# Filler matmuls on the tensor engine at the boundaries between phases, paced by the residual-update semaphores

A Trainium2 kernel in raw Bass, reviewed for correctness before it was run.

## The reference

~~~python
import jax, jax.numpy as jnp
from jax import lax
import numpy as np
D_MODEL = 1024
BATCH = 1
SEQ = 256
DEPTH = 2
CHUNK = 64
PLE_DIM = 256
D_FF = 2752
EPS = 1e-6
N_EVEN = (DEPTH + 1) // 2
N_ODD = DEPTH // 2
GDN_HEADS = 4
GDN_DK = 128
GDN_DV = 128
GDN_CONV = 4
GDN_QK = GDN_HEADS * GDN_DK
GDN_VW = GDN_HEADS * GDN_DV
MLA_HEADS = 4
MLA_Q_LORA = 384
MLA_KV_LORA = 256
MLA_NOPE = 128
MLA_ROPE = 64
MLA_V = 128
MLA_QBLOCK = 128
ROPE_THETA = 10000.0
SWA_HEADS = 16
SWA_KV_HEADS = 4
SWA_HEAD_DIM = 64
SWA_WINDOW = 128
SWA_WIN_CHUNKS = SWA_WINDOW // CHUNK
SWA_QKV = (SWA_HEADS + 2 * SWA_KV_HEADS) * SWA_HEAD_DIM
IN0_SIZES = (GDN_QK, GDN_QK, GDN_VW, GDN_VW, GDN_HEADS, GDN_HEADS, MLA_Q_LORA, MLA_KV_LORA, MLA_ROPE)
IN0_WIDTH = sum(IN0_SIZES)
MIX0_WIDTH = GDN_VW + MLA_HEADS * MLA_V
kernel_name = 'hybrid_streaming_encoder_block'
def _rms(x):
    xf = x.astype(jnp.float32)
    return (xf * lax.rsqrt(jnp.mean(xf * xf, axis=-1, keepdims=True) + EPS)).astype(x.dtype)
def rmsnorm(x, w):
    return _rms(x) * w
def l2norm(x):
    xf = x.astype(jnp.float32)
    return xf * lax.rsqrt(jnp.sum(xf * xf, axis=-1, keepdims=True) + EPS)
def swiglu(x, w_gu, w_down):
    g, u = jnp.split(x @ w_gu, 2, axis=-1)
    return (jax.nn.silu(g) * u) @ w_down
def causal_dwconv(x, w):
    k_w, c = w.shape
    return lax.conv_general_dilated(x, w[:, None, :], window_strides=(1,), padding=[(k_w - 1, 0)],
                                    dimension_numbers=('NWC', 'WIO', 'NWC'), feature_group_count=c)
def rope(x, pos):
    half = x.shape[-1] // 2
    inv = ROPE_THETA ** (-jnp.arange(half, dtype=jnp.float32) / half)
    ang = pos.astype(jnp.float32)[:, None] * inv[None, :]
    cos, sin = jnp.cos(ang)[:, None, :], jnp.sin(ang)[:, None, :]
    xf = x.astype(jnp.float32)
    x1, x2 = xf[..., :half], xf[..., half:]
    return jnp.concatenate([x1 * cos - x2 * sin, x2 * cos + x1 * sin], axis=-1).astype(x.dtype)
def gated_delta_rule(q, k, v, g, beta):
    b_, s_, h_, dk = q.shape
    dv = v.shape[-1]
    n = s_ // CHUNK
    def blk(t):
        return jnp.moveaxis(t.reshape((b_, n, CHUNK, h_) + t.shape[3:]), 3, 1)
    q, k, v, g, beta = blk(q) * dk ** -0.5, blk(k), blk(v), blk(g), blk(beta)
    gc = jnp.cumsum(g, axis=-1)
    idx = jnp.arange(CHUNK)
    lower = idx[:, None] >= idx[None, :]
    strict = idx[:, None] > idx[None, :]
    decay = jnp.exp(jnp.where(lower, gc[..., :, None] - gc[..., None, :], -jnp.inf))
    kb = k * beta[..., None]
    l_mat = jnp.where(strict, jnp.einsum('bhncd,bhnjd->bhncj', kb, k) * decay, 0.0)
    rhs = jnp.concatenate([v * beta[..., None], kb * jnp.exp(gc)[..., None]], axis=-1)
    sol = lax.linalg.triangular_solve(l_mat + jnp.eye(CHUNK, dtype=l_mat.dtype), rhs,
                                      left_side=True, lower=True, unit_diagonal=True)
    u, w = sol[..., :dv], sol[..., dv:]
    attn = jnp.einsum('bhncd,bhnjd->bhncj', q, k) * decay
    g_last = gc[..., -1]
    q_dec = q * jnp.exp(gc)[..., None]
    k_dec = k * jnp.exp(g_last[..., None] - gc)[..., None]
    def step(state, xs):
        qd, kd, uu, ww, at, gl = xs
        v_new = uu - jnp.einsum('bhcd,bhde->bhce', ww, state)
        o = jnp.einsum('bhcd,bhde->bhce', qd, state) + jnp.einsum('bhcj,bhje->bhce', at, v_new)
        state = state * jnp.exp(gl)[..., None, None] + jnp.einsum('bhcd,bhce->bhde', kd, v_new)
        return state, o
    xs = tuple(jnp.moveaxis(t, 2, 0) for t in (q_dec, k_dec, u, w, attn, g_last))
    state0 = jnp.zeros((b_, h_, dk, dv), q.dtype)
    _, o = lax.scan(step, state0, xs)
    return jnp.transpose(o, (1, 0, 3, 2, 4)).reshape(b_, s_, h_, dv)
def mla_attention(q, k, v):
    b_, s_, h_, dqk = q.shape
    nb = s_ // MLA_QBLOCK
    scale = dqk ** -0.5
    kpos = jnp.arange(s_)
    qb = jnp.swapaxes(q.reshape(b_, nb, MLA_QBLOCK, h_, dqk), 0, 1)
    starts = jnp.arange(nb) * MLA_QBLOCK
    def block(args):
        qi, s0 = args
        qpos = s0 + jnp.arange(MLA_QBLOCK)
        limit = (qpos // CHUNK + 1) * CHUNK
        mask = kpos[None, :] < limit[:, None]
        s = jnp.einsum('bqhd,bkhd->bhqk', qi, k).astype(jnp.float32) * scale
        s = jnp.where(mask[None, None], s, -jnp.inf)
        pr = jax.nn.softmax(s, axis=-1).astype(v.dtype)
        return jnp.einsum('bhqk,bkhd->bqhd', pr, v)
    o = lax.map(block, (qb, starts))
    return jnp.swapaxes(o, 0, 1).reshape(b_, s_, h_, v.shape[-1])
def swa_sink_attention(q, k, v, sinks):
    b_, s_, hq, d = q.shape
    hkv = k.shape[2]
    grp = hq // hkv
    n = s_ // CHUNK
    qc = q.reshape(b_, n, CHUNK, hkv, grp, d)
    def band(t):
        tc = t.reshape(b_, n, CHUNK, hkv, d)
        parts = [jnp.pad(tc, ((0, 0), (sh, 0), (0, 0), (0, 0), (0, 0)))[:, :n]
                 for sh in range(SWA_WIN_CHUNKS - 1, -1, -1)]
        return jnp.concatenate(parts, axis=2)
    kb, vb = band(k), band(v)
    key_chunk = jnp.arange(n)[:, None] - jnp.arange(SWA_WIN_CHUNKS - 1, -1, -1)[None, :]
    valid = jnp.repeat(key_chunk >= 0, CHUNK, axis=1)
    s = jnp.einsum('bnqhgd,bnkhd->bnhgqk', qc, kb).astype(jnp.float32) * d ** -0.5
    s = jnp.where(valid[None, :, None, None, None, :], s, -jnp.inf)
    sink = jnp.broadcast_to(sinks.astype(jnp.float32).reshape(hkv, grp)[None, None, :, :, None, None],
                            s.shape[:-1] + (1,))
    pr = jax.nn.softmax(jnp.concatenate([s, sink], axis=-1), axis=-1)[..., :-1].astype(v.dtype)
    o = jnp.einsum('bnhgqk,bnkhd->bnqhgd', pr, vb)
    return o.reshape(b_, s_, hq, d)
def even_mixer(h, pos, w_in, conv_w, a_log, dt_bias, out_norm, q_norm, w_uq, kv_norm, w_ukv, w_out):
    b_, s_, _ = h.shape
    points = np.cumsum(IN0_SIZES)[:-1].tolist()
    q, k, v, z, a, bt, cq, ckv, kr = jnp.split(h @ w_in, points, axis=-1)
    qkv = jax.nn.silu(causal_dwconv(jnp.concatenate([q, k, v], axis=-1), conv_w))
    q, k, v = jnp.split(qkv, [GDN_QK, 2 * GDN_QK], axis=-1)
    qa = l2norm(q.reshape(b_, s_, GDN_HEADS, GDN_DK))
    ka = l2norm(k.reshape(b_, s_, GDN_HEADS, GDN_DK))
    va = v.reshape(b_, s_, GDN_HEADS, GDN_DV).astype(jnp.float32)
    g = -jnp.exp(a_log.astype(jnp.float32)) * jax.nn.softplus(a.astype(jnp.float32) + dt_bias.astype(jnp.float32))
    beta = jax.nn.sigmoid(bt.astype(jnp.float32))
    o_a = gated_delta_rule(qa, ka, va, g, beta).astype(h.dtype)
    o_a = (rmsnorm(o_a, out_norm) * jax.nn.silu(z.reshape(b_, s_, GDN_HEADS, GDN_DV))).reshape(b_, s_, GDN_VW)
    qm = (rmsnorm(cq, q_norm) @ w_uq).reshape(b_, s_, MLA_HEADS, MLA_NOPE + MLA_ROPE)
    q_nope, q_rope = qm[..., :MLA_NOPE], rope(qm[..., MLA_NOPE:], pos)
    kvm = (rmsnorm(ckv, kv_norm) @ w_ukv).reshape(b_, s_, MLA_HEADS, MLA_NOPE + MLA_V)
    k_nope, v_b = kvm[..., :MLA_NOPE], kvm[..., MLA_NOPE:]
    k_rope = jnp.broadcast_to(rope(kr[:, :, None, :], pos), (b_, s_, MLA_HEADS, MLA_ROPE))
    o_b = mla_attention(jnp.concatenate([q_nope, q_rope], axis=-1),
                        jnp.concatenate([k_nope, k_rope], axis=-1), v_b).reshape(b_, s_, MLA_HEADS * MLA_V)
    return jnp.concatenate([o_a, o_b], axis=-1) @ w_out
def odd_mixer(h, w_qkv, b_qkv, sinks, w_o, b_o):
    b_, s_, _ = h.shape
    qkv = h @ w_qkv + b_qkv
    nq = SWA_HEADS * SWA_HEAD_DIM
    nk = SWA_KV_HEADS * SWA_HEAD_DIM
    q, k, v = jnp.split(qkv, [nq, nq + nk], axis=-1)
    o = swa_sink_attention(q.reshape(b_, s_, SWA_HEADS, SWA_HEAD_DIM),
                           k.reshape(b_, s_, SWA_KV_HEADS, SWA_HEAD_DIM),
                           v.reshape(b_, s_, SWA_KV_HEADS, SWA_HEAD_DIM), sinks)
    return o.reshape(b_, s_, nq) @ w_o + b_o
def setup_inputs(seed: int = 0) -> dict:
    key = jax.random.key(seed)
    ks = list(jax.random.split(key, 40))
    def nk():
        return ks.pop()
    def w(shape, fan_in):
        return jax.random.normal(nk(), shape, jnp.float32) * fan_in ** -0.5
    def gain(shape):
        return 1.0 + 0.02 * jax.random.normal(nk(), shape, jnp.float32)
    def small(shape, s=0.02):
        return s * jax.random.normal(nk(), shape, jnp.float32)
    dt = jnp.exp(jax.random.uniform(nk(), (N_EVEN, GDN_HEADS), jnp.float32, np.log(1e-3), np.log(1e-1)))
    dt_bias = dt + jnp.log(-jnp.expm1(-dt))
    return {
        'x': jax.random.normal(nk(), (BATCH, SEQ, D_MODEL), jnp.float32),
        'p': jax.random.normal(nk(), (DEPTH, BATCH, SEQ, PLE_DIM), jnp.float32),
        'ffn1_pre': gain((DEPTH, D_MODEL)),
        'ffn1_wgu': w((DEPTH, D_MODEL, 2 * D_FF), D_MODEL),
        'ffn1_wd': w((DEPTH, D_FF, D_MODEL), D_FF),
        'ffn1_post': gain((DEPTH, D_MODEL)),
        'mix_pre': gain((DEPTH, D_MODEL)),
        'mix_post': gain((DEPTH, D_MODEL)),
        'ffn2_pre': gain((DEPTH, D_MODEL)),
        'ffn2_wgu': w((DEPTH, D_MODEL, 2 * D_FF), D_MODEL),
        'ffn2_wd': w((DEPTH, D_FF, D_MODEL), D_FF),
        'ffn2_post': gain((DEPTH, D_MODEL)),
        'ple_gate_w': w((DEPTH, D_MODEL, D_MODEL), D_MODEL),
        'ple_gate_b': small((DEPTH, D_MODEL)),
        'ple_proj': w((DEPTH, PLE_DIM, D_MODEL), PLE_DIM),
        'ple_norm': gain((DEPTH, D_MODEL)),
        'ab_w_in': w((N_EVEN, D_MODEL, IN0_WIDTH), D_MODEL),
        'gdn_conv': w((N_EVEN, GDN_CONV, 2 * GDN_QK + GDN_VW), GDN_CONV),
        'gdn_a_log': jnp.log(jax.random.uniform(nk(), (N_EVEN, GDN_HEADS), jnp.float32, 1.0, 16.0)),
        'gdn_dt_bias': dt_bias,
        'gdn_out_norm': gain((N_EVEN, GDN_DV)),
        'mla_q_norm': gain((N_EVEN, MLA_Q_LORA)),
        'mla_w_uq': w((N_EVEN, MLA_Q_LORA, MLA_HEADS * (MLA_NOPE + MLA_ROPE)), MLA_Q_LORA),
        'mla_kv_norm': gain((N_EVEN, MLA_KV_LORA)),
        'mla_w_ukv': w((N_EVEN, MLA_KV_LORA, MLA_HEADS * (MLA_NOPE + MLA_V)), MLA_KV_LORA),
        'ab_w_out': w((N_EVEN, MIX0_WIDTH, D_MODEL), MIX0_WIDTH),
        'swa_w_qkv': w((N_ODD, D_MODEL, SWA_QKV), D_MODEL),
        'swa_b_qkv': small((N_ODD, SWA_QKV)),
        'swa_sinks': small((N_ODD, SWA_HEADS), 0.5),
        'swa_w_o': w((N_ODD, SWA_HEADS * SWA_HEAD_DIM, D_MODEL), SWA_HEADS * SWA_HEAD_DIM),
        'swa_b_o': small((N_ODD, D_MODEL)),
    }
def reference(x, p, ffn1_pre, ffn1_wgu, ffn1_wd, ffn1_post, mix_pre, mix_post, ffn2_pre, ffn2_wgu, ffn2_wd,
              ffn2_post, ple_gate_w, ple_gate_b, ple_proj, ple_norm, ab_w_in, gdn_conv, gdn_a_log, gdn_dt_bias,
              gdn_out_norm, mla_q_norm, mla_w_uq, mla_kv_norm, mla_w_ukv, ab_w_out, swa_w_qkv, swa_b_qkv,
              swa_sinks, swa_w_o, swa_b_o):
    pos = jnp.arange(x.shape[1])
    for i in range(DEPTH):
        j = i // 2
        x = x + 0.5 * rmsnorm(swiglu(rmsnorm(x, ffn1_pre[i]), ffn1_wgu[i], ffn1_wd[i]), ffn1_post[i])
        h = rmsnorm(x, mix_pre[i])
        if i % 2 == 0:
            m = even_mixer(h, pos, ab_w_in[j], gdn_conv[j], gdn_a_log[j], gdn_dt_bias[j], gdn_out_norm[j],
                           mla_q_norm[j], mla_w_uq[j], mla_kv_norm[j], mla_w_ukv[j], ab_w_out[j])
        else:
            m = odd_mixer(h, swa_w_qkv[j], swa_b_qkv[j], swa_sinks[j], swa_w_o[j], swa_b_o[j])
        x = x + rmsnorm(m, mix_post[i])
        x = x + 0.5 * rmsnorm(swiglu(rmsnorm(x, ffn2_pre[i]), ffn2_wgu[i], ffn2_wd[i]), ffn2_post[i])
        gate = jax.nn.sigmoid(_rms(x) @ ple_gate_w[i] + ple_gate_b[i])
        x = x + gate * rmsnorm(p[i] @ ple_proj[i], ple_norm[i])
    return x
_drawn_inputs = setup_inputs
def setup_inputs(seed=0):
    import zlib
    import numpy as np
    out = dict(_drawn_inputs(seed))
    spreads = {}
    factors = {'ffn1_pre': 2.761,
     'ffn1_post': 3.975,
     'mix_post': 3.116,
     'ffn2_pre': 4.833,
     'ffn2_post': 7.102,
     'ple_gate_b': 8.0,
     'ple_norm': 6.616,
     'gdn_out_norm': 4.132,
     'mla_q_norm': 8.0,
     'mla_kv_norm': 7.987,
     'swa_sinks': 8.0}
    for name, (base, spread) in spreads.items():
        noise = np.random.default_rng([zlib.crc32(name.encode()), seed]).standard_normal(out[name].shape)
        drawn = base * np.exp(spread * noise) if base else spread * noise
        out[name] = __import__('jax').numpy.asarray(drawn.astype(out[name].dtype))
    for name, factor in factors.items():
        out[name] = (out[name] * factor).astype(out[name].dtype)
    return out
~~~

## The kernel before

This version passed the check below.

Parts that the change does not touch are left out, as marked.

~~~python
from contextlib import ExitStack
import numpy as np
import concourse.bass as bass
from concourse import mybir
F32 = mybir.dt.float32
F32R = mybir.dt.float32r
I32 = mybir.dt.int32
ALU = mybir.AluOpType
ACT = mybir.ActivationFunctionType
AX = mybir.AxisListType
P = 128
SEQ = 256
TT = SEQ // P
D = 1024
KD = D // P
BANK = 512
D_FF = 2752
FULL = D_FF // P
HALF = D_FF - FULL * P
TILES = FULL + 1
PLE = 256
KP = PLE // P
CHUNK = 64
EPS = 1e-6
RSQRT_MAGIC = float(0x5F3759DF)
RING = 6
AHEAD = 4
SLAB = 1024
COL_FFN1, COL_MIX, COL_FFN2, COL_CONV = 0, 16, 32, 48
COL_QN, COL_KVN, COL_BQK, COL_ONE = 96, 99, 101, 111
CONSTS = ["ident", "upto", "same", "first", "second", "add_upto", "add_before", "pairs"]
C_AT = {name: P * i for i, name in enumerate(CONSTS)}
LEVELS = 6
C_LEVEL = P * len(CONSTS)
C_COS = C_LEVEL + P * LEVELS
C_SIN = C_COS + 64
C_ALL = C_SIN + 64
def shape_constants():
    r = np.arange(P)
    row, col = r[:, None], r[None, :]
    same = (row // CHUNK) == (col // CHUNK)
    blocks = {
        "ident": row == col,
        "upto": same & (row <= col),
        "same": same,
        "first": (row < CHUNK) & (col >= 0),
        "second": (row >= CHUNK) & (col >= 0),
        "add_upto": np.where(same & (row <= col), 0.0, -1e30),
        "add_before": np.where(same & (col < row), 0.0, 1e30),
        "pairs": np.where((row // 2 == col // 2) & (col < row), -1.0, 0.0),
    }
    out = [np.asarray(blocks[n], np.float32) for n in CONSTS]
    for level in range(LEVELS):
        b = 1 << level
        pair = (row // (2 * b) == col // (2 * b)) & ((row // b) % 2 == 0) & ((col // b) % 2 == 1)
        out.append(np.where(pair, -1.0, 0.0).astype(np.float32))
    half = 32
    inv = np.float32(10000.0) ** (-np.arange(half, dtype=np.float32) / np.float32(half))
    ang = np.arange(SEQ, dtype=np.float32)[:, None] * inv[None, :].astype(np.float32)
    for fn in (np.cos, np.sin):
        out.append(fn(ang).astype(np.float32).reshape(TT, P, half).transpose(1, 0, 2).reshape(P, TT * half))
    return np.ascontiguousarray(np.concatenate(out, axis=1))
class Slabs:
    def __init__(self):
        self.load = []
        self.size = []
        self.loaded = []
        self.total = [0] * RING
    def add(self, parts, width, pieces):
        n = len(self.load)
        self.load.append(pieces)
        self.size.append((parts, width))
        self.total[n % RING] += 16 * len(pieces)
        self.loaded.append(self.total[n % RING])
        return n
def k_rows(w, k, c0=0, c1=None):
    return w[k * P:(k + 1) * P, c0:(w.shape[1] if c1 is None else c1)]
def encoder(nc, io, out, phases):
    ctx = ExitStack()
    with ctx:
        def sem(name):
            return ctx.enter_context(nc.semaphore(name))
        origin = -(-nc.sbuf_base // 32) * 32
        ctx.enter_context(nc.sbuf_tensor("fence", [P, 207 * 256], F32))
        def at_kb(name, kb, shape, dt=F32):
            return nc.alloc_sbuf_tensor_at(name, shape, dt, offset=origin + int(kb * 1024))
        raw = at_kb("raw", 0, [P, RING, SLAB])
        hi = at_kb("hi", 24, [P, RING, SLAB], F32R)
        lo = at_kb("lo", 48, [P, RING, SLAB], F32R)
        x = at_kb("x", 72, [P, TT, D])
        xn = at_kb("xn", 80, [P, TT, D])
        xT_hi = at_kb("xT_hi", 88, [P, KD, SEQ], F32R)
        xT_lo = at_kb("xT_lo", 96, [P, KD, SEQ], F32R)
        gain = at_kb("gain", 104, [P, 2, D])
        tmp = at_kb("tmp", 112, [P, TT, D])
        const = at_kb("const", 120, [P, C_ALL])
        bias_hi = at_kb("bias_hi", 128, [P, D], F32R)
        bias_lo = at_kb("bias_lo", 132, [P, D], F32R)
        ones = at_kb("ones", 136, [P, P])
        ones_r = at_kb("ones_r", 136.5, [P, P], F32R)
        rows = at_kb("rows", 137, [P, P])
        cols = at_kb("cols", 137.5, [P, P])
        st = at_kb("st", 138, [P, 192])
        SCOPE = 139
        sil = at_kb("sil", SCOPE, [P, 2, SEQ])
        h = at_kb("h", SCOPE + 2, [P, 3, SEQ])
        h_hi = at_kb("h_hi", SCOPE + 5, [P, 3, SEQ], F32R)
        h_lo = at_kb("h_lo", SCOPE + 8, [P, 3, SEQ], F32R)
        p_in = at_kb("p_in", SCOPE + 11, [P, TT, PLE])
        pT_hi = at_kb("pT_hi", SCOPE + 13, [P, KP, SEQ], F32R)
        pT_lo = at_kb("pT_lo", SCOPE + 15, [P, KP, SEQ], F32R)
        pn = at_kb("pn", SCOPE + 17, [P, TT, D])
        bias = at_kb("bias", SCOPE + 25, [P, D])
        qkT = at_kb("qkT", SCOPE, [P, 10, SEQ])
        val = at_kb("val", SCOPE + 10, [P, TT, 256])
        prob = at_kb("prob", SCOPE + 12, [P, 2, 2048])
        probT = at_kb("probT", SCOPE + 28, [P, 2, 2048])
        sink = at_kb("sink", SCOPE + 44, [P, 16])
        soft = at_kb("soft", SCOPE + 44.5, [P, 6, 32])
        GH = 4
        convT = at_kb("convT", SCOPE, [P, 3 * GH, SEQ])
        knT = at_kb("knT", SCOPE, [P, GH, SEQ])
        qnT = at_kb("qnT", SCOPE + 4, [P, GH, SEQ])
        qdT = at_kb("qdT", SCOPE + 8, [P, GH, SEQ])
        wT = at_kb("wT", SCOPE, [P, TT * GH, P])
        k_tok = at_kb("k_tok", SCOPE + 12, [P, TT, BANK])
        o_tok = at_kb("o_tok", SCOPE + 12, [P, TT, BANK])
        q_tok = at_kb("q_tok", SCOPE + 16, [P, TT, BANK])
        u_tok = at_kb("u_tok", SCOPE + 16, [P, TT, BANK])
        k_dec = at_kb("k_dec", SCOPE + 20, [P, TT, BANK])
        rhs = at_kb("rhs", SCOPE + 24, [P, TT * GH, 2 * P])
        attnT = at_kb("attnT", SCOPE + 32, [P, TT * GH, P])
        lmat = at_kb("lmat", SCOPE + 36, [P, TT * GH, P])
        inv_u = at_kb("inv_u", SCOPE + 40, [P, TT * GH, P])
        inv_t = at_kb("inv_t", SCOPE + 44, [P, TT * GH, P])
        cross = at_kb("cross", SCOPE + 48, [P, TT * GH, P])
# ... lines 137 to 141 left out
        Q_LORA, KV_LORA, ROPE = 384, 256, 64
        KL = (Q_LORA + KV_LORA) // P
# ... lines 144 to 156 left out
        y = ctx.enter_context(nc.psum_tensor("y", [P, TT, D], F32))
        q = ctx.enter_context(nc.psum_tensor("q", [P, 4, BANK], F32))
# ... lines 159 to 169 left out
        def add_cols(w, at):
            wk = w.rearrange("(k p) c -> p k c", p=P)
            pieces, done = [], 0
            for c, m in at:
                pieces.append(lambda n, c=c, m=m, done=done:
                              (view(n, KD)[:, :, done:done + m], wk[:, :, c:c + m]))
                done += m
            return slabs.add(P, KD * P, pieces)
        SWA_H, SWA_KV, HD = 16, 4, 64
# ... lines 179 to 183 left out
        TILE_ORDER = [0, 2, 3, 4, 5, 1, 6, 7, 8, 9]
# ... lines 185 to 194 left out
        W_A, W_KV = 8 + Q_LORA, KV_LORA + ROPE
# ... lines 196 to 215 left out
        N_A, N_KV, N_TILE, N_Z, N_UQ, N_UKV, N_OUT = 0, 4, 8, 20, 24, 27, 29
# ... lines 217 to 222 left out
        ffns, toks, slab_at = {}, {}, {}
        y_of, squares_of, gain_of, norm_of = {}, {}, {}, {}
        y_last, xn_base, xT_base, act_base, n_xn, n_xT, n_act = {}, {}, {}, {}, 0, 0, 0
        def together(name):
            return name.startswith("ffn") or name == "mix1"
        n_row_loads = 3 + 6
        n_bias_loads = 4
        for name in phases:
# ... lines 231 to 260 left out
            xn_base[name], xT_base[name], act_base[name] = n_xn, n_xT, n_act
            if together(name):
                n_xn, n_xT, n_act = n_xn + 2, n_xT + KD, n_act + 2
            else:
                n_xn, n_xT = n_xn + 4, n_xT + 2 * KD
            norm_of[name] = len(norm_of)
            if kind != "gate":
                squares_of[name] = len(squares_of)
                gain_of[name] = (len(gain_of), {"ffn1_": "ffn1_post", "ffn2_": "ffn2_post",
                                                "mix": "mix_post"}[kind], layer)
        N = len(slabs.load)
        mains = phases
        norm_col = {"ffn1_": COL_FFN1, "ffn2_": COL_FFN2, "mix": COL_MIX}
        def gain_col(name, k):
# ... lines 275 to 286 left out
        gain_loaded = [sem("gain_loaded0"), sem("gain_loaded1")]
        y_first, y_sq, p_scaled = sem("y_first"), sem("y_sq"), sem("p_scaled")
        x_ready, x_sq, x_rms, xn_ready = sem("x_ready"), sem("x_sq"), sem("x_rms"), sem("xn_ready")
        xn_turned, xT_hi_ready, xT_ready = sem("xn_turned"), sem("xT_hi_ready"), sem("xT_ready")
        p_turned, pT_hi_ready, pT_ready = sem("p_turned"), sem("pT_hi_ready"), sem("pT_ready")
# ... lines 292 to 331 left out
        M_SCALE = 192 ** -0.5
# ... lines 333 to 340 left out
        BATCHES = [(1, 0, 8, y_flat, 64, 256), (0, 0, 16, q_flat, 0, 128), (1, 8, 8, y_flat, 64, 256)]
# ... lines 342 to 351 left out
        MIXED = [(0, 2, slice(0, 4), 1), (1, 0, slice(0, 4), 0), (1, 1, slice(4, 8), 0), (2, 3, slice(4, 8), 1)]
# ... lines 353 to 355 left out
        TURNS = (LOOP1 - LOOP0) // 2
# ... lines 357 to 379 left out
        def inv_rms(v, link, to, b, at_, done=None):
            half, scratch = (st[:, at_ + i:at_ + i + 1] for i in range(2))
            if b is not None:
                link(v.tensor_scalar(half, b, -0.5 / D, half, ALU.mult, ALU.add))
            link(v.tensor_scalar(to.bitcast(I32), half.bitcast(I32), -0.5, RSQRT_MAGIC - 2.0 ** 22 - 2.0 ** 30,
# ... lines 385 to 439 left out
        def _(sp):
# ... lines 441 to 497 left out
            for t in range(TT):
                for half in range(2):
                    c = slice(half * BANK, (half + 1) * BANK)
                    sp.wait_ge(x_ready, 4 * (len(mains) - 1) + 2 * t + half + 1)
                    sp.dma_start(out[0, t * P:(t + 1) * P, c], x[:, t, c]).then_inc(stored, 16)
            sp.wait_ge(stored, 64)
        @block.gpsimd
        def _(pool):
            uses = list(gain_of)
            steps = [0]
            def link(ins, more=0):
                steps[0] += 1
                ins.then_inc(pool_step, 1)
                pool.wait_ge(pool_step, steps[0])
            def load_gain(u):
                _, name, layer = gain_of[uses[u]]
# ... lines 514 to 538 left out
            load_gain(0)
            for j, name in enumerate(mains):
                b = norm_of[name]
                if j and not mains[j - 1].startswith("gate"):
                    pool.wait_ge(y_sq, 3 * squares_of[mains[j - 1]] + 3)
                    first_sum(nc.gpsimd, link, st[:, 2:3], 48)
                    inv_rms(nc.gpsimd, link, st[:, 9:10], None, 48, done=y_rms)
                t = 0 if together(name) else 1
                c = 4 + 2 * t
                pool.wait_ge(x_sq, 4 * b + 2 * t + 1)
# ... lines 549 to 560 left out
                if j:
                    pool.wait_ge(x_ready, 4 * b)
                    if mains[j - 1] in gain_of:
                        load_gain_after(mains[j - 1])
                if name == "mix0":
                    start_mix0()
                if name == "mix1":
                    start_mix1()
                if name.startswith("ffn2_"):
# ... lines 570 to 575 left out
                    load_gain_after("p" + name)
            if not mains[-1].startswith("gate"):
                pool.wait_ge(y_sq, 3 * squares_of[mains[-1]] + 3)
                first_sum(nc.gpsimd, link, st[:, 2:3], 48)
                inv_rms(nc.gpsimd, link, st[:, 9:10], None, 48, done=y_rms)
        @block.scalar
        def _(act):
# ... lines 583 to 599 left out
            def squares_y(name, t):
                wait_y(name, t)
                if t == 0:
                    square(xn[:, 0, half_of(0)], y[:, 0, half_of(0)], 0).then_inc(y_sq, 1)
                    act.wait_ge(yg_ready, squares_of[name] + 1)
                    square(xn[:, 0, half_of(1)], y[:, 0, half_of(1)], 1).then_inc(y_sq, 1)
                else:
                    square(xn[:, 1, :], y[:, 1, :], 2).then_inc(y_sq, 1)
            def squares_x(b, t):
                for j in range(2):
                    if b == 0:
                        act.wait_ge(x_loaded[t], 16)
                    else:
                        act.wait_ge(x_ready, 4 * (b - 1) + 2 * t + j + 1)
                    square(xn[:, t, half_of(j)], x[:, t, half_of(j)], 4 + 2 * t + j).then_inc(x_sq, 1)
            def turned(name, t):
# ... lines 616 to 624 left out
            def normed_x(b):
                act.wait_ge(x_rms, b + 1)
                for j in range(2):
                    nc.scalar.activation(xn[:, 0, half_of(j)], x[:, 0, half_of(j)], ACT.Copy,
                                         scale=st[:, 10:11]).then_inc(xn_act, 1)
            def boundary(before, name):
                if before and not before.startswith("gate"):
                    squares_y(before, 0)
                    squares_y(before, 1)
                if name is None:
                    return
                b = norm_of[name]
                squares_x(b, 0)
                if together(name):
                    squares_x(b, 1)
                    normed_x(b)
# ... lines 641 to 866 left out
            act.wait_ge(cols_ready, 1)
            turned_all(mains[0])
            for n in range(2, AHEAD):
                split_hi(n)
            act.wait_ge(bias_loaded, 16 * n_bias_loads)
            nc.scalar.activation(bias_hi[:, :], bias[:, :], ACT.Copy).then_inc(bias_hi_ready, 1)
            act.wait_ge(ones_set, 1)
            nc.scalar.activation(ones_r[:, :], ones[:, :], ACT.Copy).then_inc(ones_r_set, 1)
            for j, name in enumerate(mains):
                if j:
                    boundary(mains[j - 1], name)
                if name.startswith("ffn"):
                    ffn(name)
# ... lines 880 to 883 left out
                elif name == "mix0":
                    even(name)
            boundary(mains[-1], None)
        @block.vector
        def _(dve):
            steps = [0]
            def link(ins):
                steps[0] += 1
                ins.then_inc(dve_step, 1)
                dve.wait_ge(dve_step, steps[0])
            def rsqrt(to, ms, half, scratch, wide, done, by=1):
                link(nc.vector.tensor_scalar(to.bitcast(I32), ms.bitcast(I32), -0.5, RSQRT_MAGIC,
# ... lines 896 to 916 left out
            def add_scaled(t):
                for j in range(2):
                    c = half_of(j)
                    nc.vector.scalar_tensor_tensor(x[:, t, c], tmp[:, t, c], st[:, 8 + t:9 + t], x[:, t, c],
                                                   ALU.mult, ALU.add).then_inc(x_ready, 1)
            def add_gated(name, t):
                l = int(name[-1])
                for j in range(2):
                    c = half_of(j)
                    dve.wait_ge(gate_ready, 4 * l + 2 * t + j + 1)
                    link(nc.vector.scalar_tensor_tensor(tmp[:, t, c], xn[:, t, c], 1.0, pn[:, t, c],
                                                        ALU.add, ALU.mult))
                    nc.vector.tensor_tensor(x[:, t, c], tmp[:, t, c], x[:, t, c], ALU.add).then_inc(x_ready, 1)
            def normed_x(b, t, own):
                if own:
# ... lines 932 to 947 left out
            def turned_all(name):
                for k in range(KD):
                    dve.wait_ge(xT_hi_ready, xT_base[name] + k // 2 * 2 + 2)
                    nc.vector.scalar_tensor_tensor(xT_lo[:, k, :], turned_whole(k), gain_col(name, k),
                                                   xT_hi[:, k, :].bitcast(F32), ALU.mult, ALU.subtract) \
                        .then_inc(xT_ready, 1)
            def boundary(before, name):
                gated = before.startswith("gate")
                b = norm_of[name] if name else None
                if gated:
                    add_gated(before, 0)
                else:
                    u, s_ = gain_of[before][0], squares_of[before]
                    c = 0.5 if before.startswith("ffn") else 1.0
                    dve.wait_ge(gain_loaded[u % 2], 16 * (u // 2 + 1))
                    dve.wait_ge(y_first, y_of[before] + 1)
                    gained(before, 0, 1, c).then_inc(yg_ready, 1)
                    dve.wait_ge(y_sq, 3 * s_ + 1)
                    first_sum(nc.vector, link, st[:, 0:1], 32)
                    link(gained(before, 0, 0, c))
                    dve.wait_ge(y_sq, 3 * s_ + 2)
                    inv_rms(nc.vector, link, st[:, 8:9], st[:, 1:2], 32)
                    add_scaled(0)
                    dve.wait_ge(y_sq, 3 * s_ + 3)
                    gained(before, 1, 0, c).then_inc(dve_step, 1)
                    steps[0] += 1
                ahead_first = name and not together(name)
                if ahead_first:
                    normed_x(b, 0, True)
                if not gated:
                    link(gained(before, 1, 1, c))
                if ahead_first:
                    turned(name, 0)
                if gated:
                    add_gated(before, 1)
                else:
                    dve.wait_ge(y_rms, s_ + 1)
# ... lines 985 to 1235 left out
                        dve.wait_ge(inv_made, i * 4 + (2 * t + 2))
                        for place, bank in ((inv_t, t), (inv_u, 2 + t)):
                            nc.vector.tensor_tensor(place[:, r, :], heads(q[:, bank, :]), place[:, r, :], ALU.add) \
                                .then_inc(inv_ready, 1)
                c = C_LEVEL + (LEVELS - 1) * P
                for t in range(TT):
                    masked_cross(t, TT * (LEVELS - 1) + t + 1,
                                 const[:, c:c + P].unsqueeze(1).to_broadcast([P, 4, P]))
                dve.wait_ge(dec_ready, 1)
                dve.wait_ge(tok_ready, 2)
                link(nc.vector.tensor_tensor(gs[:, 200:208], beta, gs[:, 96:104], ALU.mult))
                for t in range(TT):
                    r = slice(4 * t, 4 * t + 4)
                    dve.wait_ge(inv_made, 4 * (LEVELS - 2) + t + 1)
                    nc.vector.tensor_tensor(inv_u[:, r, :], heads(q[:, 2 + t, :]), inv_u[:, r, :], ALU.add) \
                        .then_inc(inv_ready, 1)
                for t in range(TT):
                    r = slice(4 * t, 4 * t + 4)
                    nc.vector.tensor_tensor(rhs[:, r, P:2 * P], heads(k_tok[:, t, :]),
                                            per_head(gs[:, 200 + 4 * t:204 + 4 * t]), ALU.mult).then_inc(rhs_ready, 1)
                for t in range(TT):
                    r = slice(4 * t, 4 * t + 4)
                    dve.wait_ge(m_exp, t + 1)
                    link(nc.vector.reciprocal(m_soft[:, 3, r], m_soft[:, 2, r]))
                    p = m_prob_of(t)
                    nc.vector.tensor_tensor(p, p, m_soft[:, 3, r].unsqueeze(2).to_broadcast(list(p.shape)),
                                            ALU.mult).then_inc(m_prob_ready, 1)
                for t in range(TT):
                    nc.vector.tensor_tensor(heads(k_dec[:, t, :]), heads(k_tok[:, t, :]),
                                            per_head(gs[:, 104 + 4 * t:108 + 4 * t]), ALU.mult).then_inc(rhs_ready, 1)
                for n in range(2):
                    ahead(n0 + N_UKV + n)
                dve.wait_ge(m_turned, 3)
                nc.vector.tensor_copy(m_probT[:, 2 * BANK:3 * BANK], y[:, 1, BANK:2 * BANK]).then_inc(m_probT_dve, 1)
                def mixed_lo(j, block, place):
                    dve.wait_ge(emix_hi, j + 1)
                    nc.vector.tensor_tensor(xT_lo[:, block:block + 2, :].rearrange("p m c -> p (m c)"), place,
                                            xT_hi[:, block:block + 2, :].bitcast(F32)
                                            .rearrange("p m c -> p (m c)"), ALU.subtract).then_inc(emix_ready, 1)
                dve.wait_ge(solved_kept, 2)
                for n in range(4):
                    t, r = n // 2, slice((n % 2) * CHUNK, (n % 2 + 1) * CHUNK)
                    if n:
                        dve.wait_ge(read_out, n)
                        nc.vector.tensor_tensor(v_new[r, t, :], u_tok[r, t, :], q[r, 0, :], ALU.subtract) \
                            .then_inc(v_new_ready, 1)
                    if n == 3:
                        break
                    dve.wait_ge(kv_made, n + 1)
                    if n == 0:
                        nc.vector.tensor_copy(states[1][:, :, :].rearrange("p h c -> p (h c)"), q[:, 2, :]) \
                            .then_inc(state_ready, 4)
                    else:
                        if n == 1:
                            for j in range(2):
                                mixed_lo(j, 4 + 2 * j, y[:, 0, j * BANK:(j + 1) * BANK])
                        for hd in range(GH):
                            c = 112 + 8 * (n % 2) + 4 * t + hd
                            nc.vector.scalar_tensor_tensor(states[(n + 1) % 2][:, hd, :], states[n % 2][:, hd, :],
                                                           gs[:, c:c + 1], q[:, 2, hd * P:(hd + 1) * P],
                                                           ALU.mult, ALU.add).then_inc(state_ready, 1)
                        if n == 1:
                            ahead(n0 + N_OUT)
                dve.wait_ge(z_ready, 1)
                for t in range(TT):
                    dve.wait_ge(o_sq, t + 1)
                    link(nc.vector.reduce_sum(st[:, 152 + 4 * t:156 + 4 * t], heads(k_dec_free(t)), AX.X))
                mean_rsqrt(st[:, 160:168], st[:, 152:160], P, wide=True, at_=168)
                for t in range(TT):
                    link(nc.vector.tensor_tensor(heads(o_tok[:, t, :]), heads(q[:, 1 + 2 * t, :]),
                                                 per_head(st[:, 160 + 4 * t:164 + 4 * t]), ALU.mult))
                    nc.vector.tensor_tensor(o_tok[:, t, :], o_tok[:, t, :], z_gate[:, t, :], ALU.mult) \
                        .then_inc(o_ready, 1)
                for k in range(1, 3):
                    ahead(n0 + N_OUT + k)
                for j in range(2):
                    mixed_lo(2 + j, 2 * j, q[:, j, :])
                for k in range(3, KD):
                    ahead(n0 + N_OUT + k)
            nc.vector.memset(rows[:, :], 1.0).then_inc(rows_clear, 1)
            nc.vector.memset(bias[:, :], 0.0).then_inc(bias_clear, 1)
            nc.vector.memset(ones[:, :], 1.0).then_inc(ones_set, 1)
            normed_x(0, 1, True)
            split_lo(0)
            split_lo(1)
            dve.wait_ge(cols_ready, 1)
            turned_all(mains[0])
            for n in range(2, AHEAD):
                split_lo(n)
            dve.wait_ge(bias_hi_ready, 1)
            nc.vector.tensor_tensor(bias_lo[:, :], bias[:, :], bias_hi[:, :].bitcast(F32), ALU.subtract) \
                .then_inc(bias_ready, 1)
            for j, name in enumerate(mains):
                if j:
                    boundary(mains[j - 1], name)
                if name.startswith("ffn"):
                    ffn(name)
                elif name.startswith("gate"):
                    gate(name)
                elif name == "mix1":
                    odd(name)
                elif name == "mix0":
                    even(name)
            boundary(mains[-1], None)
        @block.tensor
        def _(pe):
            def split_product(to, a_hi, a_lo, b_hi, b_lo, start, stop):
                nc.tensor.matmul(to, a_hi, b_hi, start=start, stop=False)
                nc.tensor.matmul(to, a_hi, b_lo, start=False, stop=False)
                return nc.tensor.matmul(to, a_lo, b_hi, start=False, stop=stop)
            def turn(name, t):
                for k in range(KD):
                    if k % 4 == 0:
                        pe.wait_ge(xn_ready, xn_base[name] + 2 * t + k // 4 + 1)
                    if k == 4 and t:
                        pe.wait_ge(xT_ready, xT_base[name] + 8)
                    mm = nc.tensor.transpose(turned_at(t, k), xn[:, t, k * P:(k + 1) * P], ident)
                    if k % 2:
                        mm.then_inc(xn_turned, 1)
            def turn_all(name):
                for t in range(TT):
                    for k in range(KD):
                        if k % 4 == 0 and t == 0:
                            pe.wait_ge(xn_act, act_base[name] + k // 4 + 1)
                        elif k % 4 == 0:
                            pe.wait_ge(xn_ready, xn_base[name] + k // 4 + 1)
                        mm = nc.tensor.transpose(turned_whole(k)[:, t * P:(t + 1) * P],
                                                 xn[:, t, k * P:(k + 1) * P], ident)
                        if t and k % 2:
                            mm.then_inc(xn_turned, 1)
            def wait_xT(name, t, k):
                pe.wait_ge(xT_ready, xT_base[name] + 8 * t + k // 2 * 2 + 2)
            def lead(name, product, count):
                turn(name, 0)
                for j in range(count - 1):
                    product(j, 0)
                turn(name, 1)
                product(count - 1, 0)
                for j in range(count):
                    product(j, 1)
            def bias_rows(t, r):
                for half in range(2):
                    c = half_of(half)
                    nc.tensor.matmul(y[:, t, c], ones_r[r:r + 1, :], bias_hi[r:r + 1, c], start=True, stop=False)
                    nc.tensor.matmul(y[:, t, c], ones_r[r:r + 1, :], bias_lo[r:r + 1, c], start=False, stop=False)
            def row_slab(n, k, t, aT_hi, aT_lo, start, stop):
                a = slice(t * P, (t + 1) * P)
                for half in range(2):
                    c = half_of(half)
                    mm = split_product(y[:, t, c], aT_hi[:, k, a], aT_lo[:, k, a],
                                       hi[:, n % RING, c], lo[:, n % RING, c], start, stop)
                return mm
            def row_slabs(n0, i0, i1, aT_hi, aT_lo, first, last, block=lambda i: i, more=False):
                body = i1 - 2 if last else i1
                for i in range(i0, body):
                    pe.wait_ge(lo_ready, n0 + i + 1)
                    for t in range(TT):
                        mm = row_slab(n0 + i, block(i), t, aT_hi, aT_lo, first and i == i0,
                                      not last and not more and i == i1 - 1)
                    mm.then_inc(slab_used, 1)
                if last:
                    for t in range(TT):
                        for i in range(body, i1):
                            pe.wait_ge(lo_ready, n0 + i + 1)
                            mm = row_slab(n0 + i, block(i), t, aT_hi, aT_lo, False, i == i1 - 1)
                            if t:
                                mm.then_inc(slab_used, 1)
                        if t == 0:
                            mm.then_inc(y_first, 1)
            def column_tile(to, n, name=None):
                for k in range(KD):
                    if name and k % 2 == 0:
                        wait_xT(name, 0, k)
                    w = slice(k * P, (k + 1) * P)
                    mm = split_product(to, hi[:, n % RING, w], lo[:, n % RING, w],
                                       xT_hi[:, k, :], xT_lo[:, k, :], k == 0, k == KD - 1)
                mm.then_inc(slab_used, 1)
            def down(n, t, F, f, i=None, start=False, stop=False):
                m = P if f < FULL else HALF
                pe.wait_ge(lo_ready, at(i, n + 1, 6))
                pe.wait_ge(h_lo_ready, at(i, F + 1, 2))
                a = slice(t * P, (t + 1) * P)
                for half in range(2):
                    c = half_of(half)
                    mm = split_product(y[:, t, c], h_hi[0:m, slot(f), a], h_lo[0:m, slot(f), a],
                                       hi[0:m, n % RING, c], lo[0:m, n % RING, c], start, stop)
                if stop and t == 0:
                    mm.then_inc(y_first, 1)
                return mm
            def ffn(name):
                number = ffns[name][1]
                n_of = slab_at[name]
                F0 = TILES * number
                def gu(f, i=None):
                    n, F = n_of["g", f], F0 + f
                    if F >= 2:
                        pe.wait_ge(h_ready, at(i, F - 1, 2))
                    pe.wait_ge(lo_ready, at(i, n + 1, 6))
                    column_tile(q[:, f % 2, 0:SEQ], n, None if f else name)
                    if f < FULL:
                        pe.wait_ge(lo_ready, at(i, n + 2, 6))
                        column_tile(q[:, f % 2, SEQ:2 * SEQ], n + 1)
                def d(f, i=None):
                    for t in range(TT):
                        mm = down(n_of["d", f], t, F0 + f, f, i, start=f == 0)
                    mm.then_inc(slab_used, 1)
                turn_all(name)
                gu(0)
                if extra(name):
                    turn_embeddings(name)
                gu(1)
                if extra(name):
                    l = int(name[-1])
                    pe.wait_ge(pT_ready, l + 1)
                    row_slabs(n_of["p", 0], 0, KP, pT_hi, pT_lo, True, False)
                    gu(2)
                    pe.wait_ge(p_scaled, TT * (l + 1))
                    pe.wait_ge(p_sq, TT * (l + 1))
                    d(0)
                    d(1)
                else:
                    d(0)
                    gu(2)
                    d(1)
                with pe.Fori(0, TURNS) as i:
                    for f in (LOOP0, LOOP0 + 1):
                        gu(f, i)
                        d(f - 1, i)
                gu(LOOP1)
                d(LOOP1 - 1)
                gu(FULL - 1)
# ... lines 1467 to 1582 left out
            def even(name):
# ... lines 1584 to 1638 left out
                def gram(s_, b):
# ... lines 1640 to 1645 left out
                    mm.then_inc(grams, 1)
                def project(part, first, count, width, made, wide_at):
                    pe.wait_ge(lo_ready, n0 + part + count)
                    for hd in range(GH):
                        for k in range(count):
                            w = slice(hd * width, hd * width + P)
                            s_ = (n0 + part + k) % RING
                            mm = split_product(y[:, 0, hd * SEQ:(hd + 1) * SEQ], hi[:, s_, w], lo[:, s_, w],
                                               latT_hi[:, first + k, :], latT_lo[:, first + k, :],
                                               k == 0, k == count - 1)
                    mm.then_inc(made, 1)
                    for t in range(TT):
                        a = slice(t * P, (t + 1) * P)
                        for k in range(count):
                            s_ = (n0 + part + k) % RING
                            w_hi, w_lo = (v[:, s_, 0:GH * width].rearrange("p (h c) -> p h c", h=GH)[:, :, P:width]
                                          for v in (hi, lo))
                            mm = split_product(y[:, 1, t * wide_at:(t + 1) * wide_at], latT_hi[:, first + k, a],
                                               latT_lo[:, first + k, a], w_hi, w_lo, k == 0, k == count - 1)
                            if t == TT - 1:
                                mm.then_inc(slab_used, 1)
# ... lines 1667 to 1820 left out
            pe.wait_ge(cols_ready, 1)
            for name in mains:
                if name.startswith("ffn"):
                    ffn(name)
# ... lines 1825 to 1831 left out
_INS = ["x", "p", "ffn1_pre", "ffn1_wgu", "ffn1_wd", "ffn1_post", "mix_pre", "mix_post", "ffn2_pre", "ffn2_wgu",
# ... lines 1833 to 1835 left out
PHASES = ["ffn1_0", "mix0", "ffn2_0", "gate0", "ffn1_1", "mix1", "ffn2_1", "gate1"]
def kernel(**inputs):
# ... lines 1838 to 1842 left out
    io = {n[3:]: nc.dram_tensor(n, a.shape, mybir.dt.from_np(a.dtype), kind="ExternalInput").ap()
          for n, a in arrays.items()}
    out = nc.dram_tensor("out", (1, SEQ, D), F32, kind="ExternalOutput").ap()
# ... lines 1846 to 1849 left out
~~~

## The change

Between two phases the tensor engine sits idle while the post-norm, the residual update and the next pre-norm run on the other engines, and an idle PE array falls back to its half-rate clock. The new `stay_warm` breaks that gap up. At each boundary it waits for milestones that the boundary already produces (`y_sq`, the first half of `x_ready`, then all of it where both token tiles are normed together). After each milestone it issues `WARM` = 4 throwaway 128×128 products of `ones` into bank 3 of `q`, so that the next phase's transposes and matmuls start on a warmer clock.

~~~diff
--- before.py
+++ after.py
@@ -22,8 +22,9 @@
 KP = PLE // P
 CHUNK = 64
 EPS = 1e-6
 RSQRT_MAGIC = float(0x5F3759DF)
+WARM = 4
 RING = 6
 AHEAD = 4
 SLAB = 1024
 COL_FFN1, COL_MIX, COL_FFN2, COL_CONV = 0, 16, 32, 48
@@ -1342,9 +1343,25 @@
             def split_product(to, a_hi, a_lo, b_hi, b_lo, start, stop):
                 nc.tensor.matmul(to, a_hi, b_hi, start=start, stop=False)
                 nc.tensor.matmul(to, a_hi, b_lo, start=False, stop=False)
                 return nc.tensor.matmul(to, a_lo, b_hi, start=False, stop=stop)
+            def stay_warm(name):
+                b = norm_of[name]
+                if not b:
+                    return
+                before = mains[b - 1]
+                steps = [(x_ready, 4 * b - 2)]
+                if before in squares_of:
+                    steps = [(y_sq, 3 * squares_of[before] + 3)] + steps
+                if together(name):
+                    steps.append((x_ready, 4 * b))
+                for signal, count in steps:
+                    pe.wait_ge(signal, count)
+                    for _ in range(WARM):
+                        nc.tensor.matmul(q[:, 3, 0:P], ones[:, :], ones[:, :], start=True, stop=True)
             def turn(name, t):
+                if t == 0:
+                    stay_warm(name)
                 for k in range(KD):
                     if k % 4 == 0:
                         pe.wait_ge(xn_ready, xn_base[name] + 2 * t + k // 4 + 1)
                     if k == 4 and t:
@@ -1352,8 +1369,9 @@
                     mm = nc.tensor.transpose(turned_at(t, k), xn[:, t, k * P:(k + 1) * P], ident)
                     if k % 2:
                         mm.then_inc(xn_turned, 1)
             def turn_all(name):
+                stay_warm(name)
                 for t in range(TT):
                     for k in range(KD):
                         if k % 4 == 0 and t == 0:
                             pe.wait_ge(xn_act, act_base[name] + k // 4 + 1)
~~~

## The check

The check is the build for the chip, then a run in the instruction-level simulator with its race detector on. The run must end, and the outputs must be finite and agree with the reference within bounds. The ways it can end:

A. it passes
B. a data race: two accesses to the same memory (SBUF, PSUM or DRAM) that nothing orders, a PSUM bank conflict among them
C. a semaphore race: a wait that different increments can meet, or an increment or clear that is not ordered with a wait and can change what the wait sees
D. deadlock or hang: instructions wait on each other for ever, whether the build finds the cycle, the simulator stops, or the run times out
E. NaN or inf turns up in an output or on the way
F. wrong values: finite, but they differ from the reference by more than the check allows
G. a read of memory that was never written or still holds another tile's data, or an access out of bounds
H. the build refuses the kernel: no space, an operand or instruction that the hardware rules do not allow, or a check of the builder such as low-precision accumulation
I. the chip stops the program with an error

## The review, before the run

The change adds only PE instructions: waits on two existing semaphores, reads of `ones`, and writes to `q[:, 3, 0:P]`. It can fail through a cycle of waits, an access to bank 3 that nothing orders, a read of `ones` that nothing orders, or a lost accumulation bit.

**Counts.** `x_ready` rises by 4 per boundary, all on DVE (`add_scaled` or `add_gated`, two tiles × two halves). So 4b−2 means tile 0 is updated before norm b, and 4b means both tiles are. `y_sq` rises by 3 per phase that has squares, all on ACT. `squares_of` gives ffn1_0=0, mix0=1, ffn2_0=2, ffn1_1=3, mix1=4, ffn2_1=5. Gates are excluded, and `if before in squares_of` matches that. Each semaphore has one producer and only grows, so no wait can be met by the wrong increment.

**Deadlock, mix0 and gates (`turn`, t = 0).** PE waits `y_sq` 3s+3, then `x_ready` 4b−2. DVE runs `add_scaled(0)`, waits `y_sq` 3s+3, and only then runs `normed_x(b, 0, True)`, which feeds the `xn_ready` that PE already needed. Both new waits are therefore implied by the old one. The count 4b would have been dangerous here, because DVE reaches `turned(name, 0)`, which needs PE's transposes, before it finishes tile 1. It is added only under `together(name)`.

**Deadlock, ffn and mix1 (`turn_all`).** ACT runs `squares_x(b, 1)`, which waits for `x_ready` up to 4b, before the `normed_x` that raises `xn_act`. So 4b was already implied. DVE gets there through `y_rms` from the pool or `gate_ready` from ACT, neither of which needs later PE work. `ahead_first` is false, so DVE does not wait for a transpose in between. For b = 4 and a gate before it, the steps are 14 and 16; both come from `add_gated`, and PE waits for them after all gate products have been issued.

**`ones`.** DVE memsets it and raises `ones_set`, and ACT waits for that before its phase loop. At b = 1 the first new wait is `y_sq`, raised by ACT after that point, so the read is ordered. Its address, 136 to 136.5 KB, overlaps no other tile shown.

**Bank 3, earlier readers.**
- ffn: the gate/up products use `f % 2`, banks 0 and 1. The whole-sequence transposes are eight 256-column pieces, which fits all four banks of `q`. DVE waits `xT_hi_ready` before its own read, and PE waits `xT_ready` through k = 7 in the first column tile.
- Embedding transposes: PE waits `pT_ready` before consuming them.
- mix0: DVE reads `q[:, 1 + 2 * t, :]`, bank 3 for t = 1, and then raises `o_ready`. The output projection needs the mixed tiles made from it.
- mix1: the output projection likewise consumes every mixed block.
- Gate: its last products need all of `xT_ready`.

**Bank 3, during the fillers.** ACT squares and DVE `gained` read `y`, and the norms work in SBUF. `y` and `q` occupy separate banks, so no two engines meet in one bank.

**Bank 3, afterwards.** The next writers are PE instructions, in order. A reader waits on a signal from the real producer, such as `xn_turned`. The existing code already signals only on the last of several PE writes.

**Accumulation bits.** Each filler is `start=True, stop=True`. The PSUM page of the Trainium skill says such a start clears the bits over the whole 2 KiB bank, so an open group in bank 3 would lose its sum. None is open: the previous phase is finished and the next has not begun. The result is 128.0, finite and unused.

**Legality.** The operands are fp32, K = M = N = 128, and the fp32 output fits in one bank. `norm_of[name]` is the index into `mains`, and b = 0 returns early.

**Least trust:** the choice of bank 3 in `turn`, because the start of `even` and the gate and the definition of `turned_at` are not shown. PE work parked in bank 3 before `lead` would be overwritten. The visible `lead` begins with `turn(name, 0)`, and nothing visible suggests such work.

A 0.89, B 0.05, C 0.01, D 0.02, E 0.003, F 0.015, G 0.004, H 0.006, I 0.002.
Forecast: A.

## The result

The version passed the check.

## Which parts matter

Each of these was run through the same check:

- the change without its part at lines 1356 to 1356 (from `for t in range(TT):`) of the kernel before: passed the check

## Why

The version passed, and so did the run that left out the call in `turn_all`. Neither run failed, so no run isolates a line that the pass depends on. What follows is a reading of the code that agrees with both.

**What was added.** By `PHASES`, `turn` serves mix0, gate0 and gate1, and `turn_all` serves the phases for which `together(name)` holds, ffn1_0 among them. ffn1_0 has b = 0 and returns early. The three `turn` boundaries issue 8 filler products each: two steps of `WARM` = 4. Of the `turn_all` boundaries, ffn1_1 follows a gate and issues 8; ffn2_0, mix1 and ffn2_1 issue 12 each. That makes 68.

**Waits at `turn`.** At mix0, b = 1 and the steps are `y_sq` ≥ 3 and `x_ready` ≥ 2. In `boundary` on DVE the order is `add_scaled(0)`, `dve.wait_ge(y_sq, 3 * s_ + 3)`, `normed_x(b, 0, True)`, `turned(name, 0)`, and only then tile 1's update. The first transpose already waited for `xn_ready`, which comes out of `normed_x` after both milestones. The new waits ask for nothing later than that.

**Waits at `turn_all`.** `if together(name):` adds `x_ready` ≥ 4b. ACT meets the same count in `squares_x(b, 1)` before `normed_x(b)` raises `xn_act`, which the first transpose waits for. DVE skips `turned(name, 0)` here, because `ahead_first` is false. The run without this call also passed, so nothing in the kernel needs it for correctness. In that run the 4b branch never executes.

**A slip that would hang (not run).** Suppose 4b were waited for at mix0 too. On PE that wait stands in `stay_warm`, before the transposes of tile 0. On DVE `turned(name, 0)`, which consumes those transposes, stands before the update of tile 1 that brings `x_ready` to 4b. PE would wait for DVE's later update, and DVE for PE's later transposes.

**Bank 3 of `q`.** The fillers write `q[:, 3, 0:P]`. Earlier readers are finished by then. In mix0, DVE reads `q[:, 1 + 2 * t, :]` under `link` before the increment of `o_ready`, on which the output projection depends through the mixed tiles. The ffn gate/up products use `f % 2`, so banks 0 and 1. While the fillers run, the boundary work shown reads `y` in PSUM, and otherwise SBUF. The next writers are PE instructions, which the TensorE page of the Trainium skill says start and complete in program order. Reading bank 3 without a wait on its own producer, or choosing a bank of `y` that `gained` still reads, could have let two engines meet (not run).

**Accumulation bits.** Each filler has `start=True, stop=True`. The PSUM page of the Trainium skill says a start clears the bits of the whole bank in the quadrants written. A group left open in bank 3 would then overwrite its partial sum; none shown is open at a boundary. The filler also leaves 128.0 with the bits set in 128 columns. In this kernel the next accumulation into those columns comes after a new start in that bank, and the pass is consistent with that.

**`ones`.** DVE fills it and raises `ones_set`. ACT waits for that before its phase loop, and the first new wait in PE, `y_sq` ≥ 3, follows ACT's work in that loop.

**Not settled.** `turned_at`, `turned_whole` and the opening of `even` and of the gate are left out above, so their use of bank 3 is inferred. No timing is shown, so whether 68 fillers pay for themselves is open.

## On a chip

The pass does not show that the array stays at full clock: the TensorE page of the Trainium skill says the clock gate follows a free-running activity window of about 3.4 µs, and no run shown measures whether four 128-column products per milestone fill enough of it. That the fillers meet no other engine in bank 3 rests on the code's waits and on the race detector's pass; nothing shown ran on a chip.

## The review in hindsight

The review was right. The step that decided it was the comparison of each new wait with a wait PE already had: "Both new waits are therefore implied by the old one" for `turn`, and "So 4b was already implied" for `turn_all`. It also saw why the guard matters, by placing DVE's `turned(name, 0)` before the update of tile 1. The passing run without the `turn_all` call agrees with its view that the result of those fillers is unused.

There is one small gap. Under accumulation bits it asked only whether a filler could clear an open group. It did not ask about the reverse: the filler leaves 128.0 with bits set in columns 0 to 127, so a later write, with no start in that bank since, would add onto that. Calling the result "finite and unused" passes over this. `column_tile`, through which the visible products into `q` go, starts its group at `k == 0`, and the other visible `split_product` calls write `y`, which answers it for those products. The transposes rest on behaviour of the existing call that the review did not mention.

Its least-trusted place, the use of bank 3 around `turn`, was a fair choice, because the definitions that would close it are left out above.

## What to carry to other kernels

When filler work with waits is added to an engine, compare each new wait with the next wait that engine already has: check whether the old wait already implies the new count, and that nothing the engine issues between the two is needed to reach it. Where a milestone is reached later on one path than on another, check that the path taken does not need this engine's next instructions first. For throwaway matmuls, check both directions in the bank: the start clears the bits of any open group there, and the result left behind must not be added to by a later write.
